# Three rotating buffers for the merged-half sums, with the sums spread over the gate stages; reordered output-projection prologue on all engines and the tensor engine's pair loop unrolled

A Trainium2 kernel in raw Bass, reviewed for correctness before it was run.

## The reference

~~~python
import jax, jax.numpy as jnp
from jax import lax
import numpy as np
D_MODEL = 2048
BATCH = 1
SEQ = 512
DEPTH = 1
CHUNK = 64
N_BRANCH = 4
BRANCH_W = D_MODEL // 4
GMLP_BLOCK = 128
GMLP_GROUPS = 4
GMLP_GW = BRANCH_W // GMLP_GROUPS
HEAD_DIM = 64
N_Q_HEADS = BRANCH_W // HEAD_DIM
N_KV_HEADS = 2
Q_PER_KV = N_Q_HEADS // N_KV_HEADS
WINDOW = 128
WIN_CHUNKS = WINDOW // CHUNK
POOL_WINDOWS = (2, 4, 8, 16)
POOL_GROUPS = 4
POOL_GW = BRANCH_W // POOL_GROUPS
POOL_OUT_GW = D_MODEL // POOL_GROUPS
CONV_W = 31
D_FF = -(-8 * D_MODEL // (3 * 256)) * 256
IN_A = 2 * BRANCH_W
IN_B_Q = N_Q_HEADS * HEAD_DIM
IN_B_KV = N_KV_HEADS * HEAD_DIM
IN_B = IN_B_Q + 2 * IN_B_KV
IN_C = BRANCH_W
IN_D = 2 * BRANCH_W
D_IN = IN_A + IN_B + IN_C + IN_D
NEG = float(np.finfo(np.float32).min)
kernel_name = "hybrid_gated_parallel_mixers_chunk_causal"
def rms_norm(x, g, eps=1e-6):
    xf = x.astype(jnp.float32)
    y = xf * lax.rsqrt(jnp.mean(xf * xf, axis=-1, keepdims=True) + eps)
    return (y * g.astype(jnp.float32)).astype(x.dtype)
def layer_norm(x, g, b, eps=1e-5):
    xf = x.astype(jnp.float32)
    mu = jnp.mean(xf, axis=-1, keepdims=True)
    var = jnp.mean(jnp.square(xf - mu), axis=-1, keepdims=True)
    y = (xf - mu) * lax.rsqrt(var + eps)
    return (y * g.astype(jnp.float32) + b.astype(jnp.float32)).astype(x.dtype)
def shift_chunks(t, s):
    if s == 0:
        return t
    return jnp.concatenate([jnp.zeros_like(t[:, :s]), t[:, :-s]], axis=1)
def gmlp_mixer(za, v_g, v_b, w_s, b_s):
    B, S, _ = za.shape
    z = jax.nn.gelu(za, approximate=False)
    u, v = z[..., :BRANCH_W], z[..., BRANCH_W:]
    v = layer_norm(v, v_g, v_b)
    vb = v.reshape(B, S // GMLP_BLOCK, GMLP_BLOCK, GMLP_GROUPS, GMLP_GW)
    pos_chunk = jnp.arange(GMLP_BLOCK) // CHUNK
    mask = pos_chunk[:, None] >= pos_chunk[None, :]
    ws = jnp.where(mask[None], w_s, 0.0)
    sv = jnp.einsum('gij,bnjgc->bnigc', ws, vb) + b_s.T[None, None, :, :, None]
    return u * sv.reshape(B, S, BRANCH_W)
def sliding_window_attention(q, k, v, sinks):
    B, S, _ = q.shape
    nC = S // CHUNK
    q = q.reshape(B, nC, CHUNK, N_KV_HEADS, Q_PER_KV, HEAD_DIM)
    k = k.reshape(B, nC, CHUNK, N_KV_HEADS, HEAD_DIM)
    v = v.reshape(B, nC, CHUNK, N_KV_HEADS, HEAD_DIM)
    shifts = range(WIN_CHUNKS - 1, -1, -1)
    kb = jnp.concatenate([shift_chunks(k, s) for s in shifts], axis=2)
    vb = jnp.concatenate([shift_chunks(v, s) for s in shifts], axis=2)
    scores = jnp.einsum('bnqkgd,bnjkd->bnkgqj', q, kb).astype(jnp.float32) * (HEAD_DIM ** -0.5)
    slot_shift = (WIN_CHUNKS - 1) - jnp.arange(WINDOW) // CHUNK
    valid = jnp.arange(nC)[:, None] >= slot_shift[None, :]
    scores = jnp.where(valid[None, :, None, None, None, :], scores, NEG)
    sink = jnp.broadcast_to(sinks.astype(jnp.float32).reshape(1, 1, N_KV_HEADS, Q_PER_KV, 1, 1),
                            scores.shape[:-1] + (1,))
    p = jax.nn.softmax(jnp.concatenate([scores, sink], axis=-1), axis=-1)[..., :WINDOW]
    o = jnp.einsum('bnkgqj,bnjkd->bnqkgd', p.astype(v.dtype), vb)
    return o.reshape(B, S, BRANCH_W)
def multiscale_pool(xc, w_map, scale):
    B, S, _ = xc.shape
    xg = xc.reshape(B, S, POOL_GROUPS, POOL_GW).astype(jnp.float32)
    cs = jnp.pad(jnp.cumsum(xg, axis=1), ((0, 0), (1, 0), (0, 0), (0, 0)))
    t = jnp.arange(S)
    outs = []
    for g, w in enumerate(POOL_WINDOWS):
        upper = cs[:, 1:, g]
        lower = jnp.pad(cs[:, :S + 1 - w, g], ((0, 0), (w - 1, 0), (0, 0)))
        cnt = jnp.minimum(t + 1, w).astype(jnp.float32)[None, :, None]
        outs.append((upper - lower) / cnt - xg[:, :, g])
    pooled = jnp.stack(outs, axis=2).astype(xc.dtype)
    y = jnp.einsum('bsgc,gcd->bsgd', pooled, w_map).reshape(B, S, D_MODEL)
    return y * scale
def conformer_conv(zd, w_dw, b_dw, ln_g, ln_b, w_pw):
    a, gate = zd[..., :BRANCH_W], zd[..., BRANCH_W:]
    y = a * jax.nn.sigmoid(gate)
    y = lax.conv_general_dilated(y, w_dw[:, None, :], window_strides=(1,),
                                 padding=[(CONV_W - 1, 0)],
                                 dimension_numbers=('NWC', 'WIO', 'NWC'),
                                 feature_group_count=BRANCH_W) + b_dw
    y = jax.nn.silu(layer_norm(y, ln_g, ln_b))
    return y @ w_pw
def setup_inputs(seed: int = 0) -> dict:
    key = jax.random.key(seed)
    ks = jax.random.split(key, 32)
    L, D = DEPTH, D_MODEL
    def nrm(k, shape, scale):
        return jax.random.normal(k, shape, jnp.float32) * scale
    def gain(k, shape):
        return 1.0 + nrm(k, shape, 0.05)
    return {
        "x": nrm(ks[0], (BATCH, SEQ, D), 1.0),
        "norm_mix_pre": gain(ks[1], (L, D)),
        "norm_mix_post": gain(ks[2], (L, D)),
        "norm_ffn_pre": gain(ks[3], (L, D)),
        "norm_ffn_post": gain(ks[4], (L, D)),
        "w_in": nrm(ks[5], (L, D, D_IN), D ** -0.5),
        "a_vnorm_g": gain(ks[6], (L, BRANCH_W)),
        "a_vnorm_b": nrm(ks[7], (L, BRANCH_W), 0.02),
        "a_w_s": nrm(ks[8], (L, GMLP_GROUPS, GMLP_BLOCK, GMLP_BLOCK), GMLP_BLOCK ** -0.5),
        "a_b_s": gain(ks[9], (L, GMLP_GROUPS, GMLP_BLOCK)),
        "a_w_out": nrm(ks[10], (L, BRANCH_W, D), BRANCH_W ** -0.5),
        "b_sinks": nrm(ks[11], (L, N_Q_HEADS), 0.5),
        "b_w_out": nrm(ks[12], (L, BRANCH_W, D), BRANCH_W ** -0.5),
        "c_w_map": nrm(ks[13], (L, POOL_GROUPS, POOL_GW, POOL_OUT_GW), POOL_GW ** -0.5),
        "c_scale": gain(ks[14], (L, D)),
        "d_w_dw": nrm(ks[15], (L, CONV_W, BRANCH_W), CONV_W ** -0.5),
        "d_b_dw": nrm(ks[16], (L, BRANCH_W), 0.02),
        "d_ln_g": gain(ks[17], (L, BRANCH_W)),
        "d_ln_b": nrm(ks[18], (L, BRANCH_W), 0.02),
        "d_w_out": nrm(ks[19], (L, BRANCH_W, D), BRANCH_W ** -0.5),
        "w_gate": nrm(ks[20], (L, N_BRANCH, D, D), D ** -0.5),
        "b_gate": nrm(ks[21], (L, N_BRANCH, D), 0.02),
        "w_o": nrm(ks[22], (L, D, D), D ** -0.5),
        "w_ffn_in": nrm(ks[23], (L, D, 2 * D_FF), D ** -0.5),
        "w_ffn_out": nrm(ks[24], (L, D_FF, D), D_FF ** -0.5),
    }
def reference(x, norm_mix_pre, norm_mix_post, norm_ffn_pre, norm_ffn_post, w_in,
              a_vnorm_g, a_vnorm_b, a_w_s, a_b_s, a_w_out, b_sinks, b_w_out,
              c_w_map, c_scale, d_w_dw, d_b_dw, d_ln_g, d_ln_b, d_w_out,
              w_gate, b_gate, w_o, w_ffn_in, w_ffn_out):
    o_b = IN_A
    o_c = o_b + IN_B
    o_d = o_c + IN_C
    for l in range(DEPTH):
        h = rms_norm(x, norm_mix_pre[l])
        z = h @ w_in[l]
        za, zb, zc, zd = z[..., :o_b], z[..., o_b:o_c], z[..., o_c:o_d], z[..., o_d:]
        q = zb[..., :IN_B_Q]
        k = zb[..., IN_B_Q:IN_B_Q + IN_B_KV]
        v = zb[..., IN_B_Q + IN_B_KV:]
        y_a = gmlp_mixer(za, a_vnorm_g[l], a_vnorm_b[l], a_w_s[l], a_b_s[l]) @ a_w_out[l]
        y_b = sliding_window_attention(q, k, v, b_sinks[l]) @ b_w_out[l]
        y_c = multiscale_pool(zc, c_w_map[l], c_scale[l])
        y_d = conformer_conv(zd, d_w_dw[l], d_b_dw[l], d_ln_g[l], d_ln_b[l], d_w_out[l])
        merged = jax.nn.sigmoid(h @ w_gate[l, 0] + b_gate[l, 0]) * y_a
        merged = merged + jax.nn.sigmoid(h @ w_gate[l, 1] + b_gate[l, 1]) * y_b
        merged = merged + jax.nn.sigmoid(h @ w_gate[l, 2] + b_gate[l, 2]) * y_c
        merged = merged + jax.nn.sigmoid(h @ w_gate[l, 3] + b_gate[l, 3]) * y_d
        x = x + rms_norm(merged @ w_o[l], norm_mix_post[l])
        h2 = rms_norm(x, norm_ffn_pre[l])
        gu = h2 @ w_ffn_in[l]
        f = (jax.nn.silu(gu[..., :D_FF]) * gu[..., D_FF:]) @ w_ffn_out[l]
        x = x + rms_norm(f, norm_ffn_post[l])
    return x
_drawn_inputs = setup_inputs
def setup_inputs(seed=0):
    import zlib
    import numpy as np
    out = dict(_drawn_inputs(seed))
    spreads = {}
    factors = {'a_vnorm_g': 3.343,
     'a_vnorm_b': 8.0,
     'a_b_s': 3.03,
     'b_sinks': 8.0,
     'd_b_dw': 3.766,
     'd_ln_g': 2.732,
     'd_ln_b': 8.0,
     'b_gate': 8.0}
    for name, (base, spread) in spreads.items():
        noise = np.random.default_rng([zlib.crc32(name.encode()), seed]).standard_normal(out[name].shape)
        drawn = base * np.exp(spread * noise) if base else spread * noise
        out[name] = __import__('jax').numpy.asarray(drawn.astype(out[name].dtype))
    for name, factor in factors.items():
        out[name] = (out[name] * factor).astype(out[name].dtype)
    return out
~~~

## The kernel before

This version passed the check below.

Parts that the change does not touch are left out, as marked.

~~~python
from contextlib import ExitStack
import numpy as np
import concourse.bass as bass
from concourse import mybir
F32 = mybir.dt.float32
F16 = mybir.dt.float16
I32 = mybir.dt.int32
ALU = mybir.AluOpType
ACT = mybir.ActivationFunctionType
AX = mybir.AxisListType
P = 128
D = 2048
S = 512
HS = S // 2
KT = D // P
KP = KT // 2
BW = 512
BT = BW // P
NB = S // P
DFF = 5632
FT = DFF // P
HD = 64
CONV_W = 31
POOL_WINDOWS = (2, 4, 8, 16)
CHUNK = 64
RMS_EPS, LN_EPS = 1e-6, 1e-5
MASKED = -1e30
DVE_PAIRS = (0, 1, 2)
PE_PAIRS = (3, 4, 5)
POOL_PAIRS = (6, 7)
PE_BANKS = (0, 1, 2, 3, 4, 7)
FFN_TURNS = 10
FFN_BANK = (0, 2, 4, 0)
WSCALE = 256.0
UNSCALE = 1.0 / WSCALE
UW = KP * P
STAGES, RING = 8, 4
SU = 7
N_IN = 13
PAIRS = KT // 2
C_D, C_B, C_AV, C_AU, C_C = 0, 4, 7, 9, 11
BRANCHES = (3, 1, 0, 2)
PLAIN_O, PLAIN_FFN = 2, 4
X_SIZES = (8, 8, 7, 7, 7, 7)
XU = 2 * len(X_SIZES)
U_G0 = 4 * N_IN
U_G = U_G0 + 4 * 5
GU = 4 * (SU + 1)
U_O = U_G + (PAIRS - 1) * GU
U_OS = U_O + 4 * PLAIN_O
U_F = U_OS + SU * (PAIRS - PLAIN_O)
U_E = U_F + 4
U_FS = U_F + 4 * PLAIN_FFN
U_X = U_FS + SU * (FT - PLAIN_FFN)
U_END = U_X + XU * PAIRS
CS_G, CS_O = 0, 4 * (PAIRS - 1)
CS_F = CS_O + PAIRS - PLAIN_O
E_G, E_O = N_IN, N_IN + 4
E_F = E_O + PAIRS
E_X = E_F + PLAIN_FFN
UNIT_AT, UNIT_W, UNIT_SUMS, FREED = [], [], [], []
# ... lines 62 to 93 left out
DONE = [u + 1 for u in range(U_END)]
for n, u in enumerate((0, 4, 1, 5, 2, 3, 6, 7)):
    DONE[U_F + u] = U_F + n + 1
V_PRE, V_POST, V_FPRE, V_FPOST, V_CS = 0, KT, 2 * KT, 3 * KT, 4 * KT
V_BG = 5 * KT
V_DW = V_BG + 4 * KT
V_DB = V_DW + CONV_W * BT
V_LG = V_DB + BT
V_LB = V_LG + BT
NV = V_LB + BT
R_VG, R_VB, R_BS, R_SK = 0, BW, 2 * BW, 3 * BW
NR = 3 * BW + 8
HALF0, HALF1 = slice(0, 64), slice(64, 128)
class Count:
# ... lines 108 to 112 left out
    def now(self):
        return self.n
def at(base, per_turn=0, turn=None):
    return base if turn is None else turn * per_turn + base
def block_program(nc, x, w_in, w_gate, w_branch, w_c, w_o, w_ffn_in, w_ffn_out, vecs_d, rows_d, ws_d,
                  out, x2_spill):
    with ExitStack() as ctx:
        def sb(name, shape, dt):
            return ctx.enter_context(nc.sbuf_tensor(name, shape, dt))
        def sem(name):
            return ctx.enter_context(nc.semaphore(name))
# ... lines 124 to 143 left out
        warm = sb("warm", [P, 1], F32)
        def view(region, start, n, dt, pattern=None, **sizes):
            v = region[:, start:start + n]
            if dt != F32:
                v = v.bitcast(dt)
            return v.rearrange(pattern, **sizes) if pattern else v
        H, O, E, X = 0, K2, 2 * K2, 2 * K2 + K2 // 2
        SET = "p (h r i l s) -> p h r i l s"
# ... lines 152 to 157 left out
        a_v = view(region_f, O, b2, F32, "p (k s) -> p k s", k=BT)
        key = view(region_f, O + 2 * b2, S, F32)
        val = view(region_f, O + 2 * b2 + S, S, F32)
        val_tok = view(region_f, O + 2 * b2 + 2 * S, S, F32, "p (m d) -> p m d", m=NB)
        glu = view(region_f, O + 3 * b2, b2, F32, "p (k s) -> p k s", k=BT)
        res = view(region_f, O, K2, F32, "p (k s) -> p k s", k=KT)
        rows = view(region_f, E, NR, F32)
        wst = view(region_f, E + NR, BT * P, F32, "p (g i) -> p g i", g=BT)
        mask = view(region_f, E + NR + BT * P, 2 * P, F32)
        E_UP = E + NR + BT * P + 2 * P
        acc = view(region_f, E_UP, 2 * S, F32, "p (t s) -> p t s", t=2)
        sig1_0 = view(region_f, E_UP + 2 * S, S, F32)
        t_m = view(region_f, E, 4 * S, F32, "p (u q s) -> p u q s", u=2, q=4)
        wq_e = view(region_f, E, K2 // 2, F16, "p (u l n) -> p u l n", u=4, l=2)
        x_in = view(region_f, X, K2, F32, "p (k s) -> p k s", k=KT)
        conv = view(region_f, X, b2, F32, "p (k s) -> p k s", k=BT)
        c_x = conv
        prob_t = view(region_f, X + b2, b2, F32, "p (u m q) -> p u m q", u=2, m=2)
        sig0_0 = view(region_f, X + b2 + HS, S, F32)
        t_h = view(region_f, X + b2 + 2 * S, 2 * S, F32, "p (q s) -> p q s", q=4)
        a_vn = view(region_f, X + 2 * b2, b2, F32, "p (m c) -> p m c", m=NB)
        a_u = view(region_f, X + 3 * b2, b2, F32, "p (k s) -> p k s", k=BT)
        merged = view(region_f, X, K2, F16, SET, **set_sizes)
        h2 = merged
        x2_late = view(region_f, X, K2, F32, "p (k s) -> p k s", k=KT)
# ... lines 183 to 195 left out
        psum = ctx.enter_context(nc.psum_tensor("psum", [P, 8, S], F32))
        rinv = psum[:, 6, :]
        Q1, Q2, Q3, Q4 = 4, 5, 2, 3
        Y_BANK = 6
# ... lines 200 to 236 left out
        act_step, dve_step, pool_step = sem("act_step"), sem("dve_step"), sem("pool_step")
        def tile_set(s, k):
            return s[:, :, k % 2, k // 2, :, :]
        block = ctx.enter_context(nc.Block())
        @block.sync
        def _(sp):
            def load(q, src, width=UW):
                if q >= STAGES:
                    sp.wait_ge(lo_ready, FREED[q - STAGES])
                sp.dma_start(stage[:, q % STAGES, 0:width], src).then_inc(landed[q % STAGES], 16)
            sp.dma_start(vecs[:, :], vecs_d).then_inc(vecs_landed, 16)
            for i in range(4):
# ... lines 249 to 265 left out
            for i in range(4 * PAIRS):
                if i == 8:
                    sp.wait_ge(unit_done, U_O)
                    for r in range(2):
                        sp.dma_start(res[:, 8 * r:8 * r + 8, :], x[:, 8 * r:8 * r + 8, :]).then_inc(res_landed[r], 16)
# ... lines 271 to 279 left out
            for p in range(PAIRS):
# ... lines 281 to 285 left out
                if p == 0:
                    sp.wait_ge(unit_done, U_X)
                    sp.wait_ge(x2_spilled, 64)
                    sp.dma_start(x2_late[:, 4:KT, :], x2_spill[:, 4:KT, :]).then_inc(x2_landed[0], 16)
            sp.wait_ge(lo_ready, FREED[q - 7])
            sp.dma_start(x2_first, x2_spill[:, 0:4, :]).then_inc(x2_landed[1], 16)
            def store(b):
                sp.dma_start(out[:, 2 * b:2 * b + 2, :], x2b(2 * b, 2)).then_inc(out_stored, 16)
            for by, i in ((y_out, 0), (y_act, 0), (y_out, 1), (y_pool, 0), (y_act, 1), (y_out, 2), (y_pool, 1), (y_act, 2)):
                sp.wait_ge(by, (2 if by is y_act else 1) * (i + 1))
                store((PE_PAIRS if by is y_act else POOL_PAIRS if by is y_pool else DVE_PAIRS)[i])
            sp.wait_ge(out_stored, 16 * PAIRS)
# ... lines 298 to 371 left out
        def _(act):
# ... lines 373 to 436 left out
            def heads_high(u):
# ... lines 438 to 440 left out
                nc.scalar.activation(b_out[half, :, 0, m * P:m * P + P],
                                     psum[half, 6, :].rearrange("p (k q) -> p k q", k=4), ACT.Copy).then_inc(b_hi, 1)
            def tasks(k):
                if k == 16:
                    act.wait_ge(centered, 1)
                    nc.scalar.activation(squares, conv[:, :, :], ACT.Square).then_inc(csq_ready, 1)
                if k == 15:
                    act.wait_ge(vt_done, 1)
                    nc.scalar.activation(val_tok[:, :, :], psum[:, 7, :].rearrange("p (m d) -> p m d", m=NB),
                                         ACT.Copy).then_inc(vt_ready, 1)
                if k == 17:
                    mean_root(psum[:, 6, :], BW, LN_EPS, var_done, 1, cstd_ready)
                if k == 18:
# ... lines 454 to 458 left out
                    act.wait_ge(silu_ready, BT)
                    nc.scalar.activation(d_out[:, :, 0, :], conv[:, :, :], ACT.Copy).then_inc(d_hi, 1)
                if 0 <= k - 17 < 8:
                    evict_prob_t(k - 17)
# ... lines 463 to 469 left out
                if k == 29:
                    act.wait_ge(au_ready, BT)
                    nc.scalar.activation(a_out[:, :, 0, :], a_u[:, :, :], ACT.Copy).then_inc(a_hi, 1)
                if k == 32:
                    act.wait_ge(win_used, BT)
                    nc.scalar.activation(c_out[:, :, 0, :], c_x[:, :, :], ACT.Copy).then_inc(c_hi, 1)
            def evictions(n):
                if n < C_B:
# ... lines 478 to 506 left out
            def t_high(i):
                act.wait_ge(t_made, i + 1)
                nc.scalar.activation(tset[:, :, i, 0, :], t_h, ACT.Copy).then_inc(t_hi, 1)
            def first_gate(j):
                b, u, k = BRANCHES[j], U_G0 + 5 * j, 2 * (N_IN + j)
# ... lines 512 to 515 left out
                if j == 1:
                    act.wait_ge(y_used, 2)
                elif j >= 2:
                    act.wait_ge(sig_used, 2 * (j - 1))
# ... lines 520 to 533 left out
            def merged_high(jj):
                act.wait_ge(merged_ready, jj + 1)
                for t in range(2):
                    nc.scalar.activation(merged[:, :, t, jj, 0, :], acc[:, t, :].rearrange("p (h s) -> p h s", h=2),
                                         ACT.Copy).then_inc(m_hi, 1)
            def keep_product(u, cs, i):
                act.wait_ge(unit_done, DONE[u])
                if cs >= 1:
                    act.wait_ge(c_read, 4 * (cs - 1) + (3, 4, 2)[i])
                nc.scalar.activation(copies[:, i, :], psum[:, Q1, 0:HS], ACT.Copy).then_inc(copied, 1)
            def gate(jj, j):
                b, u, cs = BRANCHES[j], U_G + GU * (jj - 1) + (SU + 1) * j, CS_G + 4 * (jj - 1) + j
# ... lines 546 to 557 left out
                act.wait_ge(c_read, 4 * cs + 2)
                nc.scalar.activation(cb[:, 1, :], cb[:, 1, :], ACT.Sigmoid, scale=UNSCALE, bias=vecs[:, col + 1:col + 2]).then_inc(sig_ready, 1)
                hi(u + 10)
                act.wait_ge(c_read, 4 * cs + 4)
                nc.scalar.activation(cb[:, 0, :], cb[:, 0, :], ACT.Sigmoid, scale=UNSCALE, bias=vecs[:, col:col + 1]).then_inc(sig_ready, 1)
                hi(u + 11)
            merged_high(0)
            for jj in range(1, PAIRS):
                for j in range(4):
                    gate(jj, j)
            def t_high_merged(i):
                act.wait_ge(t_made, KP + i + 1)
                nc.scalar.activation(tset[:, :, i, 0, :], t_m[:, i % 2, :, :], ACT.Copy).then_inc(t_hi, 1)
            t_high_merged(0)
            merged_high(PAIRS - 1)
            def norm_tile(u, dst, gain, j, sums):
                t = j % 2
                act.wait_ge(unit_done, DONE[u])
                if t == 0 and sums > 0:
                    act.wait_ge(osq_used, 2 * sums)
                nc.scalar.activation(squares[:, t, :], psum[:, t, :], ACT.Square, scale=UNSCALE).then_inc(osq_ready, 1)
                nc.scalar.activation(dst[:, j, :], psum[:, t, :], ACT.Copy,
                                     scale=vecs[:, gain + j:gain + j + 1]).then_inc(evicted1 if t else evicted0, 1)
            act.wait_ge(act_step, 1)
            load_sqrt_table()
            t_high_merged(1)
            t_high_merged(2)
            for c in range(PLAIN_O):
                u = U_O + 4 * c
                hi(u + 4)
                if c == 0:
                    t_high_merged(3)
                else:
                    t_high_merged(7)
                hi(u + 5)
                norm_tile(u + 1, mix, V_POST, 2 * c, c)
                if c == 0:
                    t_high_merged(4)
                hi(u + 6)
                if c == 0:
                    t_high_merged(5)
                hi(u + 7)
                norm_tile(u + 3, mix, V_POST, 2 * c + 1, c)
                if c == 0:
                    t_high_merged(6)
            def mixed(c, cs, t):
                j = 2 * c + t
                act.wait_ge(c_read, 4 * cs + (2 if t else 4))
                act.wait_ge(osq_used, 2 * c + 1 - t)
                nc.scalar.activation(o_square, cb[:, t, :], ACT.Square, scale=UNSCALE).then_inc(osq_ready, 1)
                nc.scalar.activation(mix[:, j, :], cb[:, t, :], ACT.Copy,
                                     scale=vecs[:, V_POST + j:V_POST + j + 1]).then_inc(evicted1 if t else evicted0, 1)
            def o_chunk(c):
                u, cs = U_OS + SU * (c - PLAIN_O), CS_O + c - PLAIN_O
                if c == PLAIN_O:
                    act.wait_ge(osq_used, 2 * PLAIN_O)
                keep_product(u, cs, 0)
                hi(u + 4)
                hi(u + 5)
                keep_product(u + 2, cs, 1)
                hi(u + 6)
                hi(u + 7)
                keep_product(u + 4, cs, 2)
                hi(u + 8)
                hi(u + 9)
                mixed(c, cs, 1)
                hi(u + 10)
                mixed(c, cs, 0)
            for c in range(PLAIN_O, PAIRS):
                o_chunk(c)
            act.wait_ge(m_lo, KT)
            act.wait_ge(t_lo, 2 * KP)
            hi(U_E)
            hi(U_E + 1)
            norm_root(1, psum[:, 7, 0:NB], osum_ready, 1)
            for b in range(PAIRS):
                for k in (2 * b, 2 * b + 1):
                    act.wait_ge(x2_ready, k + 1 if b == 0 else 2 * b + 2)
                    nc.scalar.activation(tile_set(h2, k)[:, :, 0, :], res[:, k, :].rearrange("p (h s) -> p h s", h=2),
                                         ACT.Copy, scale=vecs[:, V_FPRE + k:V_FPRE + k + 1]).then_inc(h_hi, 1)
                if b >= 2:
                    act.wait_ge(x2sq_used, b - 1)
                nc.scalar.activation(squares[:, 2 * (b % 2):2 * (b % 2) + 2, :], res[:, 2 * b:2 * b + 2, :],
# ... lines 641 to 646 left out
            def v_pair(i):
                if i >= 2:
                    act.wait_ge(t_lo, 2 * KP + i - 1)
                for k in (2 * i, 2 * i + 1):
                    nc.scalar.activation(t_ffn[:, i % 2, k % 2::2, :], res[:, k, :].rearrange("p (h s) -> p h s", h=2),
                                         ACT.Copy, scale=vecs[:, V_FPRE + k:V_FPRE + k + 1]).then_inc(v_made, 1)
            def t_high_ffn(i):
                act.wait_ge(t_made, 2 * KP + i + 1)
                nc.scalar.activation(tset[:, :, i, 0, :], t_ffn[:, i % 2, :, :], ACT.Copy).then_inc(t_hi, 1)
            def silu(j):
                act.wait_ge(f_gate, j + 1)
                nc.scalar.activation(cb[:, 0, :], cb[:, 0, :], ACT.Silu, scale=UNSCALE).then_inc(f_silu, 1)
            def f_high(j):
                act.wait_ge(f_ready, j + 1)
                nc.scalar.activation(f[:, j, 0, :], cb[:, 0, :], ACT.Copy).then_inc(f_hi, 1)
            u = U_E + 4
            hi(u + 2)
# ... lines 664 to 723 left out
            act.wait_ge(rinv_ready, 5)
            nc.scalar.activation(rinv_sb[:, :], psum[:, 5, :], ACT.Copy).then_inc(rinv_copied, 1)
            for i, bank in enumerate(PE_BANKS):
                act.wait_ge(y_sum, i + 1)
                nc.scalar.activation(x2b(2 * PE_PAIRS[0] + i, 1), psum[:, bank, :].unsqueeze(1), ACT.Copy).then_inc(y_act, 1)
        @block.vector
        def _(dve):
            step, adds = Count(), Count()
            V = nc.vector
            def lo(u):
# ... lines 734 to 741 left out
                V.scalar_tensor_tensor(out=slot[:, 1, 0:w], in0=stage[:, q % STAGES, 0:w], scalar=WSCALE,
                                       in1=slot[:, 0, 0:w], op0=ALU.mult, op1=ALU.subtract).then_inc(lo_ready, 1)
            def lo_chunk(n):
                slots = wq_t if n % 2 else wq
                dve.wait_ge(hi_ready, 4 * n + 4)
                V.scalar_tensor_tensor(out=slots[:, :, 1, :], in0=stage[:, 4 * (n % 2):4 * (n % 2) + 4, :], scalar=WSCALE,
                                       in1=slots[:, :, 0, :], op0=ALU.mult, op1=ALU.subtract).then_inc(lo_ready, 4)
            def quarters(u):
                return [stage[:, (UNIT_AT[u] + i) % STAGES, :] for i in range(4)]
            def make_s3(u, cs):
                a, c, d, b = quarters(u)
                for q in (UNIT_AT[u], UNIT_AT[u] + 1):
                    dve.wait_ge(landed[q % STAGES], 16 * (q // STAGES + 1))
                V.tensor_tensor(c, a, c, ALU.subtract).then_inc(sums_made, 1)
            def make_s2(u, cs):
                a, c, d, b = quarters(u)
                dve.wait_ge(lo_ready, u + 2)
                dve.wait_ge(sums_made, 4 * cs + 1)
                V.tensor_tensor(d, d, c, ALU.subtract).then_inc(sums_made, 1)
# ... lines 761 to 980 left out
            def merge(jj, j, y_unit, sigs):
                i = 2 * (4 * jj + j)
                dve.wait_ge(unit_done, DONE[y_unit])
                if j == 0 and jj >= 1:
                    dve.wait_ge(m_lo, 2 * jj)
                for t in range(2):
                    c = V_CS + 2 * jj + t
                    scale = vecs[:, c:c + 1] if BRANCHES[j] == 2 else UNSCALE
                    V.scalar_tensor_tensor(out=sigs[t] if j else acc[:, t, :], in0=psum[:, Y_BANK + t, :], scalar=scale,
                                           in1=sigs[t], op0=ALU.mult, op1=ALU.mult).then_inc(y_used, 1)
                if j == 0:
                    return
                for t in range(2):
                    dve.wait_ge(y_used, i + t + 1)
                    if adds.now():
                        dve.wait_ge(sig_used, adds.now())
# ... lines 997 to 999 left out
                    else:
                        ins.then_inc(sig_used, 1)
                        adds.up()
            def merged_low(jj):
                dve.wait_ge(merged_ready, jj + 1)
                for t in range(2):
                    dve.wait_ge(m_hi, 2 * jj + t + 1)
                    V.tensor_tensor(merged[:, :, t, jj, 1, :], acc[:, t, :].rearrange("p (h s) -> p h s", h=2),
                                    merged[:, :, t, jj, 0, :], ALU.subtract).then_inc(m_lo, 1)
            def h_sums(i):
                if i == 0:
                    dve.wait_ge(b_lo, 8)
                    dve.wait_ge(h_lo, KT)
                else:
                    dve.wait_ge(t_lo, i)
                V.tensor_tensor(t_h.rearrange("p (h r) s -> p h r s", h=2), h[:, :, :, i, 0, :], h[:, :, :, i, 1, :],
                                ALU.add).then_inc(dve_step, 1)
# ... lines 1017 to 1035 left out
                    h_sums(3 * j + 2)
                if j == 3:
                    make_s2(U_G, 0)
                    make_s1(U_G, 0)
                lo(B + 7)
                if j < 2:
                    t_low(3 * j + 2, t_h, 3 * j + 3)
                lo(B + 8)
                dve.wait_ge(evicted0, E_G + j + 1)
                dve.wait_ge(evicted1, E_G + j + 1)
                merge(0, j, B + 4, (sig0_0, sig1_0))
            def m_sums(i):
                t = t_m[:, i % 2]
                dve.wait_ge(m_lo, 2 * i + 2)
                if i >= 2:
                    dve.wait_ge(t_lo, KP + i - 1)
                V.tensor_tensor(t.rearrange("p (h r) s -> p h r s", h=2), merged[:, :, :, i, 0, :], merged[:, :, :, i, 1, :],
                                ALU.add).then_inc(dve_step, 1)
                dve.wait_ge(dve_step, step.up())
                sum_halves(t)
            def m_t_low(i):
                t_low(i, t_m[:, i % 2], KP + i + 1)
            def gate(jj, j):
                u, cs = U_G + GU * (jj - 1) + (SU + 1) * j, CS_G + 4 * (jj - 1) + j
                following = (u + SU + 1, cs + 1) if cs + 1 < CS_O else None
                lo(u + 4)
                if j == 0:
                    merged_low(jj - 1)
                lo(u + 5)
                make_s4(u, cs)
                lo(u + 6)
                if following:
                    make_s3(*following)
                lo(u + 7)
                dve.wait_ge(sig_used, adds.now())
                c22_c21(u, cs)
                lo(u + 8)
                c11(u, cs)
                lo(u + 9)
                if following:
                    make_s2(*following)
                c12(u, cs)
                if following:
                    make_s1(*following)
                else:
                    m_sums(0)
                lo(u + 10)
                if not following:
                    m_sums(1)
                lo(u + 11)
                dve.wait_ge(sig_ready, 2 * cs + 2)
                merge(jj, j, u + SU, (cb[:, 0, :], cb[:, 1, :]))
            for jj in range(1, PAIRS):
                for j in range(4):
                    gate(jj, j)
            m_t_low(0)
            merged_low(PAIRS - 1)
            for i in range(2, PAIRS):
                m_sums(i)
                m_t_low(i - 1)
                lo(U_O + 2 + i)
                if i == 6:
                    make_s3(U_OS, CS_O)
            make_s2(U_OS, CS_O)
            make_s1(U_OS, CS_O)
            m_t_low(PAIRS - 1)
            lo(U_OS + 2)
            lo(U_OS + 3)
            def o_chunk(c):
                u, cs = U_OS + SU * (c - PLAIN_O), CS_O + c - PLAIN_O
                following = (u + SU, cs + 1) if c + 1 < PAIRS else None
                lo(u + 4)
                lo(u + 5)
                make_s4(u, cs)
                lo(u + 6)
                if following:
                    make_s3(*following)
                lo(u + 7)
# ... lines 1114 to 1132 left out
            def add_mix(k, n):
# ... lines 1134 to 1138 left out
                dve.wait_ge(mix_scaled, scaled_mixes.up())
                V.tensor_tensor(res[:, some, :], res[:, some, :], mix[:, some, :], ALU.add).then_inc(x2_ready, n)
            add_mix(0, 1)
            add_mix(1, 1)
# ... lines 1143 to 1161 left out
            def evict_ffn(c):
                bank = FFN_BANK[c]
                u = U_F + 4 * c
                if c >= 1:
                    dve.wait_ge(f_lo, c)
                dve.wait_ge(unit_done, DONE[u + (3 if c < 2 else 1)])
                V.tensor_tensor(cb[:, 0, :], psum[:, bank, :], rinv_sb[:, :], ALU.mult).then_inc(f_gate, 1)
                dve.wait_ge(unit_done, DONE[u + 3])
                V.scalar_tensor_tensor(out=cb[:, 1, :], in0=psum[:, bank + 1, :], scalar=UNSCALE, in1=rinv_sb[:, :],
                                       op0=ALU.mult, op1=ALU.mult).then_inc(evicted1, 1)
# ... lines 1172 to 1274 left out
        def _(pe):
            mm = nc.tensor.matmul
            def three(bank, w, w_at, x_hi, x_lo, start, stop):
                to = psum[:, bank, :]
                if len(x_hi.shape) == 3:
                    to = to.rearrange("p (h s) -> p h s", h=2)
                mm(to, w[:, 0, w_at:w_at + P], x_hi, start=start, stop=False)
                mm(to, w[:, 0, w_at:w_at + P], x_lo, start=False, stop=False)
                return mm(to, w[:, 1, w_at:w_at + P], x_hi, start=False, stop=stop)
            def three_half(bank, w, w_at, x, start, stop):
                to = psum[:, bank, 0:HS]
                mm(to, w[:, 0, w_at:w_at + P], x[:, 0, :], start=start, stop=False, skip_group_check=True)
                mm(to, w[:, 0, w_at:w_at + P], x[:, 1, :], start=False, stop=False, skip_group_check=True)
                return mm(to, w[:, 1, w_at:w_at + P], x[:, 0, :], start=False, stop=stop, skip_group_check=True)
            def plain_tile(u, t, src, slots, ready=None, bank=0):
                for r in range(2):
                    pe.wait_ge(lo_ready, u + r + 1)
                    for i in range(KP):
                        if ready:
                            ready(r, i)
                        k = 2 * i + r
                        xk = tile_set(src, k)
                        last = three(bank + t, slots[:, (u + r) % RING], i * P, xk[:, :, 0, :], xk[:, :, 1, :], k == 0, k == KT - 1)
                    last.then_inc(unit_done, 1)
            def keep_clock(n):
                for _ in range(n):
                    mm(psum[:, 4, 0:P], ones[:, :], ident[:, :], start=True, stop=True)
            def gathered_sums(done):
                for m in range(NB):
                    last = mm(psum[:, 7, m:m + 1], std[:, m * P:m * P + P], ones[:, 0:1], start=True, stop=True)
                last.then_inc(done, 1)
            def spread(i, bank=6):
                pe.wait_ge(irms_ready, i + 1)
                for m in range(NB):
                    last = mm(psum[:, bank, m * P:m * P + P], irms[:, i, m:m + 1].to_broadcast([P, P]), ident[:, :],
                              start=True, stop=True)
                last.then_inc(rinv_ready, 1)
            def first_chunk():
                for k in range(KT):
                    if k % 4 == 0:
                        pe.wait_ge(lo_ready, k // 4 + 1)
                    pe.wait_ge(h_lo, k + 1)
                    xk = tile_set(h, k)
                    for t in range(2):
                        last = three(t, wq[:, k // 4], (2 * (k % 4) + t) * P, xk[:, :, 0, :], xk[:, :, 1, :], k == 0, k == KT - 1)
                    if k % 4 == 3:
                        last.then_inc(unit_done, 1)
            def first_ffn_chunks():
                pe.wait_ge(evicted0, E_F)
                pe.wait_ge(evicted1, E_F)
                for k, c in ([(k, c) for k in range(FFN_TURNS) for c in range(2)] +
# ... lines 1326 to 1328 left out
                    if k % 4 == 0:
                        pe.wait_ge(lo_ready, (U_E if c else U_F) + k // 4 + 1)
                    xk = tile_set(h2, k)
                    for t in range(2):
                        last = three(2 * c + t, (wq_e[:, k // 4] if c else wq[:, (U_F + k // 4) % RING]), (2 * (k % 4) + t) * P,
                                     xk[:, :, 0, :], xk[:, :, 1, :], k == 0, k == KT - 1)
                    if k % 4 == 3:
                        last.then_inc(unit_done, 1)
                    if k == KT - 1 and c == 0:
                        pe.wait_ge(x2sq_used, PAIRS)
# ... lines 1339 to 1401 left out
                        pe.wait_ge(av_used, m)
                    for i in range(BT):
                        last = nc.tensor.transpose(psum[:, 7, i * P:i * P + P], a_v[:, i, m * P:m * P + P], ident[:, :])
                    last.then_inc(av_done, 1)
                if k == 28:
                    pe.wait_ge(vn_ready, 1)
                    pe.wait_ge(wst_masked, 1)
                    pe.wait_ge(pt_ready, 8)
                    for g in range(BT):
                        for m in range(NB):
                            last = mm(psum[:, 2 + g, m * P:m * P + P], a_vn[:, m, g * P:g * P + P], wst[:, g, :], start=True, stop=True)
                    last.then_inc(sv_done, 1)
            def branch(u, j, g=None, turn=None):
                b = BRANCHES[j]
                src, kts = ((a_out, BT), (b_out, BT), (c_out, 1), (d_out, BT))[b]
                for t in range(2):
                    for k in range(kts):
                        if b == 2 and turn is not None:
                            xk = [src[:, bass.ds(at(g, 1, turn), 1), l, :].rearrange("p o s -> p (o s)") for l in range(2)]
                        else:
                            xk = [src[:, g if b == 2 else k, l, :] for l in range(2)]
                        last = three(Y_BANK + t, wq[:, u % RING], (2 * k + t) * P, xk[0], xk[1], k == 0, k == kts - 1)
                last.then_inc(unit_done, 1)
            def product(u, bank, x, start):
                for i in range(KP):
                    last = three_half(bank, wq[:, u % RING], i * P, x(i), start and i == 0, i == KP - 1)
                last.then_inc(unit_done, 1)
            def strassen(s, u, cs, first=False, units=0, chunks=0, turn=None):
                pe.wait_ge(lo_ready, at(u + 1, units, turn))
                if not first:
                    pe.wait_ge(copied, at(3 * cs, 3 * chunks, turn))
                product(u, Q1, lambda i: s[:, 1, 0, i], True)
                pe.wait_ge(lo_ready, at(u + 2, units, turn))
                if not first:
                    pe.wait_ge(c_read, at(4 * cs - 2, 4 * chunks, turn))
                product(u + 1, Q2, lambda i: tset[:, 3, i], True)
                pe.wait_ge(lo_ready, at(u + 3, units, turn))
                pe.wait_ge(copied, at(3 * cs + 1, 3 * chunks, turn))
                product(u + 2, Q1, lambda i: tset[:, 1, i], False)
                pe.wait_ge(lo_ready, at(u + 4, units, turn))
                if not first:
                    pe.wait_ge(c_read, at(4 * cs, 4 * chunks, turn))
                product(u + 3, Q3, lambda i: tset[:, 2, i], True)
                pe.wait_ge(lo_ready, at(u + 5, units, turn))
                pe.wait_ge(copied, at(3 * cs + 2, 3 * chunks, turn))
                product(u + 4, Q1, lambda i: tset[:, 0, i], False)
                pe.wait_ge(lo_ready, at(u + 6, units, turn))
                product(u + 5, Q4, lambda i: s[:, 1, 1, i], True)
                pe.wait_ge(lo_ready, at(u + 7, units, turn))
                pe.wait_ge(c_read, at(4 * cs + 1, 4 * chunks, turn))
                product(u + 6, Q3, lambda i: s[:, 0, 1, i], False)
            pe.wait_ge(consts_ready, 4)
# ... lines 1454 to 1470 left out
            for j in range(4):
# ... lines 1472 to 1475 left out
                pe.wait_ge(evicted1, E_G + j)
                plain_tile(u + 2, 1, h, wq)
                tasks(2 * n + 2)
                pe.wait_ge(lo_ready, u + 5)
                if j == 0:
                    pe.wait_ge(d_lo, 1)
                    pe.wait_ge(b_lo, 8)
                    pe.wait_ge(av_used, NB)
                else:
                    pe.wait_ge((b_lo, a_lo, c_lo)[j - 1], (8, 1, 1)[j - 1])
                    pe.wait_ge(y_used, 2 * j)
                branch(u + 4, j, 0)
            def pair_stage(jj, first=False, pairs=0, turn=None):
                for j in range(4):
                    u, cs = U_G + GU * (jj - 1) + (SU + 1) * j, CS_G + 4 * (jj - 1) + j
                    strassen(h, u, cs, first and j == 0, GU * pairs, 4 * pairs, turn)
                    pe.wait_ge(lo_ready, at(u + SU + 1, GU * pairs, turn))
                    pe.wait_ge(y_used, at(2 * (4 * jj + j), 8 * pairs, turn))
                    branch(u + SU, j, jj // 2, turn)
            pe.wait_ge(t_lo, KP)
            pair_stage(1, first=True)
            with pe.Fori(0, 3) as turn:
                pair_stage(2, False, 2, turn)
                pair_stage(3, False, 2, turn)
            def merged_tiles(r, i):
                if r == 0:
                    pe.wait_ge(m_lo, 2 * i + 2)
            for c in range(PLAIN_O):
                u = U_O + 4 * c
                pe.wait_ge(evicted0, E_O + c)
                plain_tile(u, 0, merged, wq, merged_tiles if c == 0 else None)
                pe.wait_ge(evicted1, E_O + c)
                plain_tile(u + 2, 1, merged, wq)
            pe.wait_ge(t_lo, 2 * KP)
            for c in range(PAIRS - PLAIN_O):
                strassen(merged, U_OS + SU * c, CS_O + c)
            keep_clock(8)
            pe.wait_ge(osq_used, 2 * PAIRS)
            gathered_sums(osum_ready)
            spread(1)
            keep_clock(12)
            first_ffn_chunks()
            for c in (2, 3):
# ... lines 1519 to 1522 left out
                plain_tile(u + 2, 1, h2, wq, bank=FFN_BANK[c])
            pe.wait_ge(t_lo, 3 * KP)
            pe.wait_ge(evicted1, E_F + 3)
            with pe.Fori(0, (FT - PLAIN_FFN) // 4) as turn:
                for c in range(4):
                    strassen(h2, U_FS + SU * c, CS_F + c, False, 4 * SU, 4, turn)
            with pe.Fori(0, PAIRS) as turn:
                for t in range(2):
                    pe.wait_ge(evicted1 if t else evicted0, at(E_X if t else E_F, 1, turn))
                    k = 0
                    for n, kts in enumerate(X_SIZES):
                        u = U_X + len(X_SIZES) * t + n
                        pe.wait_ge(lo_ready, at(u + 1, XU, turn))
                        pe.wait_ge(f_lo, k + kts)
                        for i in range(kts):
                            last = three(t, wq[:, u % RING], i * P, f[:, k, 0, :], f[:, k, 1, :], k == 0, k == FT - 1)
                            k += 1
                        last.then_inc(unit_done, 1)
            def bring_x2(i):
                mm(psum[:, PE_BANKS[i], :], ident[:, :], x2_late[:, 2 * PE_PAIRS[0] + i, :], start=True, stop=False)
# ... lines 1543 to 1554 left out
            for i, bank in enumerate(PE_BANKS):
                pe.wait_ge(y_scaled, 2 * (i // 2) + 2)
                mm(psum[:, bank, :], ident[:, :], ffn[:, 2 * PE_PAIRS[0] + i, :], start=False, stop=True).then_inc(y_sum, 1)
def _halves(w):
    w = w.reshape(KP, 2, P, -1, 2, P)
# ... lines 1560 to 1563 left out
STRASSEN_ORDER = [0, 2, 3, 1]
def kernel(**inputs):
# ... lines 1566 to 1604 left out
    args = [nc.dram_tensor(n, v.shape, mybir.dt.from_np(v.dtype), kind="ExternalInput").ap() for n, v in arrays.items()]
    out = nc.dram_tensor("out_t", (P, KT, S), F32, kind="ExternalOutput").ap()
    x2_spill = nc.dram_tensor("x2_spill", (P, KT, S), F32).ap()
# ... lines 1608 to 1612 left out
~~~

## The change

The change shortens the stretch between the last gate stage and the output projection. The half-sums of `merged` get three rotating buffers instead of two, so the vector engine can make sums 0 to 2 inside gate stages 3 to 5, and the scalar engine can round them as soon as the old `tset` is free. The first output tile walks `merged` pair by pair, so that it consumes each pair when it is ready. The last scaled eviction of each output chunk moves behind the next chunk's first product copy, and the tensor engine's loop over pairs is unrolled with static indices.

~~~diff
--- before.py
+++ after.py
@@ -166,9 +166,9 @@
         mask = view(region_f, E + NR + BT * P, 2 * P, F32)
         E_UP = E + NR + BT * P + 2 * P
         acc = view(region_f, E_UP, 2 * S, F32, "p (t s) -> p t s", t=2)
         sig1_0 = view(region_f, E_UP + 2 * S, S, F32)
-        t_m = view(region_f, E, 4 * S, F32, "p (u q s) -> p u q s", u=2, q=4)
+        t_m = [view(region_f, i, 2 * S, F32, "p (q s) -> p q s", q=4) for i in (E, E + 2 * S, E_UP + 2 * S)]
         wq_e = view(region_f, E, K2 // 2, F16, "p (u l n) -> p u l n", u=4, l=2)
         x_in = view(region_f, X, K2, F32, "p (k s) -> p k s", k=KT)
         conv = view(region_f, X, b2, F32, "p (k s) -> p k s", k=BT)
         c_x = conv
@@ -566,10 +566,12 @@
                 for j in range(4):
                     gate(jj, j)
             def t_high_merged(i):
                 act.wait_ge(t_made, KP + i + 1)
-                nc.scalar.activation(tset[:, :, i, 0, :], t_m[:, i % 2, :, :], ACT.Copy).then_inc(t_hi, 1)
-            t_high_merged(0)
+                nc.scalar.activation(tset[:, :, i, 0, :], t_m[i % 3], ACT.Copy).then_inc(t_hi, 1)
+            act.wait_ge(unit_done, DONE[U_O - 4])
+            for i in range(3):
+                t_high_merged(i)
             merged_high(PAIRS - 1)
             def norm_tile(u, dst, gain, j, sums):
                 t = j % 2
                 act.wait_ge(unit_done, DONE[u])
@@ -579,28 +581,26 @@
                 nc.scalar.activation(dst[:, j, :], psum[:, t, :], ACT.Copy,
                                      scale=vecs[:, gain + j:gain + j + 1]).then_inc(evicted1 if t else evicted0, 1)
             act.wait_ge(act_step, 1)
             load_sqrt_table()
-            t_high_merged(1)
-            t_high_merged(2)
-            for c in range(PLAIN_O):
-                u = U_O + 4 * c
-                hi(u + 4)
-                if c == 0:
-                    t_high_merged(3)
-                else:
-                    t_high_merged(7)
-                hi(u + 5)
-                norm_tile(u + 1, mix, V_POST, 2 * c, c)
-                if c == 0:
-                    t_high_merged(4)
-                hi(u + 6)
-                if c == 0:
-                    t_high_merged(5)
-                hi(u + 7)
-                norm_tile(u + 3, mix, V_POST, 2 * c + 1, c)
-                if c == 0:
-                    t_high_merged(6)
+            t_high_merged(3)
+            u = U_O
+            hi(u + 4)
+            t_high_merged(4)
+            hi(u + 5)
+            norm_tile(u + 1, mix, V_POST, 0, 0)
+            t_high_merged(5)
+            hi(u + 6)
+            t_high_merged(6)
+            hi(u + 7)
+            norm_tile(u + 3, mix, V_POST, 1, 0)
+            t_high_merged(7)
+            hi(u + 8)
+            hi(u + 9)
+            norm_tile(u + 5, mix, V_POST, 2, 1)
+            hi(u + 10)
+            hi(u + 11)
+            norm_tile(u + 7, mix, V_POST, 3, 1)
             def mixed(c, cs, t):
                 j = 2 * c + t
                 act.wait_ge(c_read, 4 * cs + (2 if t else 4))
                 act.wait_ge(osq_used, 2 * c + 1 - t)
@@ -611,8 +611,10 @@
                 u, cs = U_OS + SU * (c - PLAIN_O), CS_O + c - PLAIN_O
                 if c == PLAIN_O:
                     act.wait_ge(osq_used, 2 * PLAIN_O)
                 keep_product(u, cs, 0)
+                if c > PLAIN_O:
+                    mixed(c - 1, cs - 1, 0)
                 hi(u + 4)
                 hi(u + 5)
                 keep_product(u + 2, cs, 1)
                 hi(u + 6)
@@ -621,11 +623,11 @@
                 hi(u + 8)
                 hi(u + 9)
                 mixed(c, cs, 1)
                 hi(u + 10)
-                mixed(c, cs, 0)
             for c in range(PLAIN_O, PAIRS):
                 o_chunk(c)
+            mixed(PAIRS - 1, CS_F - 1, 0)
             act.wait_ge(m_lo, KT)
             act.wait_ge(t_lo, 2 * KP)
             hi(U_E)
             hi(U_E + 1)
@@ -1044,18 +1046,18 @@
                 dve.wait_ge(evicted0, E_G + j + 1)
                 dve.wait_ge(evicted1, E_G + j + 1)
                 merge(0, j, B + 4, (sig0_0, sig1_0))
             def m_sums(i):
-                t = t_m[:, i % 2]
+                t = t_m[i % 3]
                 dve.wait_ge(m_lo, 2 * i + 2)
-                if i >= 2:
-                    dve.wait_ge(t_lo, KP + i - 1)
+                if i >= 3:
+                    dve.wait_ge(t_lo, KP + i - 2)
                 V.tensor_tensor(t.rearrange("p (h r) s -> p h r s", h=2), merged[:, :, :, i, 0, :], merged[:, :, :, i, 1, :],
                                 ALU.add).then_inc(dve_step, 1)
                 dve.wait_ge(dve_step, step.up())
                 sum_halves(t)
             def m_t_low(i):
-                t_low(i, t_m[:, i % 2], KP + i + 1)
+                t_low(i, t_m[i % 3], KP + i + 1)
             def gate(jj, j):
                 u, cs = U_G + GU * (jj - 1) + (SU + 1) * j, CS_G + 4 * (jj - 1) + j
                 following = (u + SU + 1, cs + 1) if cs + 1 < CS_O else None
                 lo(u + 4)
@@ -1076,30 +1078,40 @@
                     make_s2(*following)
                 c12(u, cs)
                 if following:
                     make_s1(*following)
-                else:
-                    m_sums(0)
                 lo(u + 10)
-                if not following:
-                    m_sums(1)
+                if j == 1 and 3 <= jj < 6:
+                    m_sums(jj - 3)
                 lo(u + 11)
                 dve.wait_ge(sig_ready, 2 * cs + 2)
                 merge(jj, j, u + SU, (cb[:, 0, :], cb[:, 1, :]))
             for jj in range(1, PAIRS):
                 for j in range(4):
                     gate(jj, j)
+            merged_low(PAIRS - 1)
             m_t_low(0)
-            merged_low(PAIRS - 1)
-            for i in range(2, PAIRS):
-                m_sums(i)
-                m_t_low(i - 1)
-                lo(U_O + 2 + i)
-                if i == 6:
-                    make_s3(U_OS, CS_O)
+            m_sums(3)
+            m_t_low(1)
+            m_sums(4)
+            m_t_low(2)
+            lo(U_O + 4)
+            m_sums(5)
+            m_t_low(3)
+            lo(U_O + 5)
+            m_sums(6)
+            m_t_low(4)
+            lo(U_O + 6)
+            m_sums(7)
+            m_t_low(5)
+            lo(U_O + 7)
+            make_s3(U_OS, CS_O)
+            m_t_low(6)
+            lo(U_OS)
+            m_t_low(7)
+            lo(U_OS + 1)
             make_s2(U_OS, CS_O)
             make_s1(U_OS, CS_O)
-            m_t_low(PAIRS - 1)
             lo(U_OS + 2)
             lo(U_OS + 3)
             def o_chunk(c):
                 u, cs = U_OS + SU * (c - PLAIN_O), CS_O + c - PLAIN_O
@@ -1285,18 +1297,25 @@
                 to = psum[:, bank, 0:HS]
                 mm(to, w[:, 0, w_at:w_at + P], x[:, 0, :], start=start, stop=False, skip_group_check=True)
                 mm(to, w[:, 0, w_at:w_at + P], x[:, 1, :], start=False, stop=False, skip_group_check=True)
                 return mm(to, w[:, 1, w_at:w_at + P], x[:, 0, :], start=False, stop=stop, skip_group_check=True)
-            def plain_tile(u, t, src, slots, ready=None, bank=0):
+            def plain_tile(u, t, src, slots, bank=0):
                 for r in range(2):
                     pe.wait_ge(lo_ready, u + r + 1)
                     for i in range(KP):
-                        if ready:
-                            ready(r, i)
                         k = 2 * i + r
                         xk = tile_set(src, k)
                         last = three(bank + t, slots[:, (u + r) % RING], i * P, xk[:, :, 0, :], xk[:, :, 1, :], k == 0, k == KT - 1)
                     last.then_inc(unit_done, 1)
+            def first_o_tile():
+                pe.wait_ge(lo_ready, U_O + 2)
+                for i in range(KP):
+                    pe.wait_ge(m_lo, 2 * i + 2)
+                    for r in range(2):
+                        xk = tile_set(merged, 2 * i + r)
+                        last = three(0, wq[:, (U_O + r) % RING], i * P, xk[:, :, 0, :], xk[:, :, 1, :], i + r == 0, i + r == KP)
+                        if i == KP - 1:
+                            last.then_inc(unit_done, 1)
             def keep_clock(n):
                 for _ in range(n):
                     mm(psum[:, 4, 0:P], ones[:, :], ident[:, :], start=True, stop=True)
             def gathered_sums(done):
@@ -1410,18 +1429,15 @@
                     for g in range(BT):
                         for m in range(NB):
                             last = mm(psum[:, 2 + g, m * P:m * P + P], a_vn[:, m, g * P:g * P + P], wst[:, g, :], start=True, stop=True)
                     last.then_inc(sv_done, 1)
-            def branch(u, j, g=None, turn=None):
+            def branch(u, j, g):
                 b = BRANCHES[j]
                 src, kts = ((a_out, BT), (b_out, BT), (c_out, 1), (d_out, BT))[b]
                 for t in range(2):
                     for k in range(kts):
-                        if b == 2 and turn is not None:
-                            xk = [src[:, bass.ds(at(g, 1, turn), 1), l, :].rearrange("p o s -> p (o s)") for l in range(2)]
-                        else:
-                            xk = [src[:, g if b == 2 else k, l, :] for l in range(2)]
-                        last = three(Y_BANK + t, wq[:, u % RING], (2 * k + t) * P, xk[0], xk[1], k == 0, k == kts - 1)
+                        x_hi, x_lo = (src[:, g if b == 2 else k, l, :] for l in range(2))
+                        last = three(Y_BANK + t, wq[:, u % RING], (2 * k + t) * P, x_hi, x_lo, k == 0, k == kts - 1)
                 last.then_inc(unit_done, 1)
             def product(u, bank, x, start):
                 for i in range(KP):
                     last = three_half(bank, wq[:, u % RING], i * P, x(i), start and i == 0, i == KP - 1)
@@ -1484,27 +1500,26 @@
                 else:
                     pe.wait_ge((b_lo, a_lo, c_lo)[j - 1], (8, 1, 1)[j - 1])
                     pe.wait_ge(y_used, 2 * j)
                 branch(u + 4, j, 0)
-            def pair_stage(jj, first=False, pairs=0, turn=None):
+            def pair_stage(jj, first=False):
                 for j in range(4):
                     u, cs = U_G + GU * (jj - 1) + (SU + 1) * j, CS_G + 4 * (jj - 1) + j
-                    strassen(h, u, cs, first and j == 0, GU * pairs, 4 * pairs, turn)
-                    pe.wait_ge(lo_ready, at(u + SU + 1, GU * pairs, turn))
-                    pe.wait_ge(y_used, at(2 * (4 * jj + j), 8 * pairs, turn))
-                    branch(u + SU, j, jj // 2, turn)
+                    strassen(h, u, cs, first and j == 0)
+                    pe.wait_ge(lo_ready, u + SU + 1)
+                    pe.wait_ge(y_used, 2 * (4 * jj + j))
+                    branch(u + SU, j, jj // 2)
             pe.wait_ge(t_lo, KP)
             pair_stage(1, first=True)
-            with pe.Fori(0, 3) as turn:
-                pair_stage(2, False, 2, turn)
-                pair_stage(3, False, 2, turn)
-            def merged_tiles(r, i):
-                if r == 0:
-                    pe.wait_ge(m_lo, 2 * i + 2)
+            for jj in range(2, PAIRS):
+                pair_stage(jj)
             for c in range(PLAIN_O):
                 u = U_O + 4 * c
                 pe.wait_ge(evicted0, E_O + c)
-                plain_tile(u, 0, merged, wq, merged_tiles if c == 0 else None)
+                if c == 0:
+                    first_o_tile()
+                else:
+                    plain_tile(u, 0, merged, wq)
                 pe.wait_ge(evicted1, E_O + c)
                 plain_tile(u + 2, 1, merged, wq)
             pe.wait_ge(t_lo, 2 * KP)
             for c in range(PAIRS - PLAIN_O):
~~~

## The check

The check is the build for the chip, then a run in the instruction-level simulator with its race detector on. The run must end, and the outputs must be finite and agree with the reference within bounds. The ways it can end:

A. it passes
B. a data race: two accesses to the same memory (SBUF, PSUM or DRAM) that nothing orders, a PSUM bank conflict among them
C. a semaphore race: a wait that different increments can meet, or an increment or clear that is not ordered with a wait and can change what the wait sees
D. deadlock or hang: instructions wait on each other for ever, whether the build finds the cycle, the simulator stops, or the run times out
E. NaN or inf turns up in an output or on the way
F. wrong values: finite, but they differ from the reference by more than the check allows
G. a read of memory that was never written or still holds another tile's data, or an access out of bounds
H. the build refuses the kernel: no space, an operand or instruction that the hardware rules do not allow, or a check of the builder such as low-precision accumulation
I. the chip stops the program with an error

## The review, before the run

**Addresses of the new `t_m` (least trusted).** `res` and `x_in` are `[P, 16, 512]` views of K2 floats, so K2 = 8192. The E region is therefore K2/2 = 4096 floats long, and X = E + 4096.
- NR = 1544, so `E_UP = E + 1544 + 512 + 256 = E + 2312`.
- `acc` covers E+2312..E+3336, and `sig1_0` covers E+3336..E+3848.
- Each new buffer is 2*S = 1024 floats. The first two cover E..E+2048, over the dead `rows` and `wst`.
- The third starts at `E_UP + 2 * S` = E+3336 and ends at E+4360, which is 264 floats past X.

`merged = view(region_f, X, K2, F16, SET, ...)` begins at X and is live. Its first 528 halfwords are `merged[:, 0, 0, 0, 0:2, :]` (tile 0, first half, high and low) and 16 columns of pair 1's high part. `t_m[2]` elements 760..1023, which are all of q=3 and eight columns of q=2, land there.

**When it bites.** `m_sums(2)` runs in gate stage jj=5, long after `merged_high(0)` and `merged_low(0)`. Those writes are ordered before it (`m_hi`, `m_lo`), so this overwrite is not itself a race. It replaces valid fp16 data with fp32 words.

`first_o_tile` then waits for `lo_ready >= U_O + 2` and `m_lo >= 2`, and reads pair 0 first. The low halfword of an fp32 sum has nearly random bits 10..14, so about 1 in 32 such halfwords has fp16 exponent 31, almost always a NaN. With 128 partitions x 264 words, that is about a thousand NaNs. A matmul contracts over partitions, so an even column of the first half stays clean with chance (31/32)^128, about 2%. PSUM bank 0 takes NaN at the first matmuls of `U_O`.

**Race from the same overlap, later.** `m_sums(5)` writes `t_m[2]` again after `lo(U_O + 4)`. Through the ring slot that orders it at most after the tile of `U_O`. `plain_tile(u + 2, 1, merged, wq)` needs only `lo_ready` `U_O+3` and `U_O+4`, both already given, and it reads tile 0. Nothing orders that read against the write. The NaN in the first output tile comes earlier in the run. If neither the operands nor the results of matmuls are checked for NaN, this race may be reported first.

**Checked and found safe.**
- Rotation: `m_sums(i)` waits for `t_lo >= KP + i - 2`, so the old reader `m_t_low(i-3)` is done. That also covers `t_hi`.
- `tset` reuse: `act.wait_ge(unit_done, DONE[U_O - 4])` follows the last gate product that reads `tset` (unit u+4 of the last stage).
- Deadlock: `t_high_merged(0..2)` need sums made in stages 3 to 5. `merged_high(7)` follows them, then `merged_low(7)`. `lo(U_O+4..7)` and the `hi` calls alternate without a cycle.
- `m_sums(0..2)` wait for `m_lo` 2, 4 and 6, already reached at jj = 3, 4 and 5.
- `first_o_tile`: start is only at i+r == 0. Stop `i + r == KP` is met only at i=7, r=1. Two increments keep `unit_done` in step.
- `make_s3(U_OS)` now precedes `lo(U_OS)`, as in the steady stages. `make_s2` still follows `lo(U_OS + 1)`.
- `mixed(c - 1, cs - 1, 0)` keeps the t=1, t=0 order of `osq_used`. The next chunk's first product needs nothing from it. The vector engine's guard on `cb[:, 0, :]` is in omitted lines and gets modest trust.
- The unrolled `pair_stage` gives the same counts as the loop, and `jj // 2` matches the former group index.

**Numerics.** The remaining reordering of sums within the first tile is harmless.

Chances: A 2%, B 35%, C 1%, D 3%, E 50%, F 7%, G 1%, H 1%, I 0%.

Forecast: E

## The result

The version produced NaN or inf.

~~~text
NonfiniteError: region_f has 512 nan elements, 0.78125%
~~~

## The repair

A later version passed the same check. Against the failing version:

~~~diff
--- before.py
+++ after.py
@@ -159,21 +159,21 @@
         key = view(region_f, O + 2 * b2, S, F32)
         val = view(region_f, O + 2 * b2 + S, S, F32)
         val_tok = view(region_f, O + 2 * b2 + 2 * S, S, F32, "p (m d) -> p m d", m=NB)
         glu = view(region_f, O + 3 * b2, b2, F32, "p (k s) -> p k s", k=BT)
         res = view(region_f, O, K2, F32, "p (k s) -> p k s", k=KT)
         rows = view(region_f, E, NR, F32)
         wst = view(region_f, E + NR, BT * P, F32, "p (g i) -> p g i", g=BT)
         mask = view(region_f, E + NR + BT * P, 2 * P, F32)
         E_UP = E + NR + BT * P + 2 * P
-        acc = view(region_f, E_UP, 2 * S, F32, "p (t s) -> p t s", t=2)
-        sig1_0 = view(region_f, E_UP + 2 * S, S, F32)
-        t_m = [view(region_f, i, 2 * S, F32, "p (q s) -> p q s", q=4) for i in (E, E + 2 * S, E_UP + 2 * S)]
+        sig1_0 = view(region_f, E_UP, S, F32)
+        acc = view(region_f, E + 6 * S, 2 * S, F32, "p (t s) -> p t s", t=2)
+        t_m = [view(region_f, i, 2 * S, F32, "p (q s) -> p q s", q=4) for i in (E, E + 2 * S, E + 4 * S)]
         wq_e = view(region_f, E, K2 // 2, F16, "p (u l n) -> p u l n", u=4, l=2)
         x_in = view(region_f, X, K2, F32, "p (k s) -> p k s", k=KT)
         conv = view(region_f, X, b2, F32, "p (k s) -> p k s", k=BT)
         c_x = conv
         prob_t = view(region_f, X + b2, b2, F32, "p (u m q) -> p u m q", u=2, m=2)
         sig0_0 = view(region_f, X + b2 + HS, S, F32)
         t_h = view(region_f, X + b2 + 2 * S, 2 * S, F32, "p (q s) -> p q s", q=4)
         a_vn = view(region_f, X + 2 * b2, b2, F32, "p (m c) -> p m c", m=NB)
         a_u = view(region_f, X + 3 * b2, b2, F32, "p (k s) -> p k s", k=BT)
~~~

## Why

**The fault.** The line that causes it is the new `t_m = [view(region_f, i, 2 * S, F32, ...) for i in (E, E + 2 * S, E_UP + 2 * S)]`. `res` has `KT` = 16 tiles of `S` = 512 floats, so K2 = 8192. `H, O, E, X = 0, K2, 2 * K2, 2 * K2 + K2 // 2` then gives X = E + 4096.

`E_UP` is E + 1544 + 512 + 256 = E + 2312. The third buffer starts at E + 3336 and is 1024 floats long, so it ends at E + 4360, which is 264 floats past X. `merged` begins at X and is live until the output projection has read it. The old `t_m` had 4 * S = 2048 floats at E and ended far below.

**Order of events.** `merged_high(0)` and `merged_low(0)` fill pair 0. `m_sums(0)` reads pair 0 in gate stage jj = 3. `m_sums(2)`, in jj = 5, writes `t_m[2]` and puts fp32 words over the first 528 fp16 places of `merged`. By the SET order "(h r i l s)" these are:
- pair 0, h = 0, r = 0, high part, 256 places;
- the low part of the same block, 256 places;
- 16 places of pair 1's high part.

The next reader is `first_o_tile`, whose first `three` takes `xk[:, :, 0, :]` for k = 0.

**The message's numbers.** That operand is [128, 2, 256], or 65536 fp16 elements of `region_f`. Half of them (h = 0) are overwritten. Half of those, 16384, are low halves of fp32 words.

If the bits there are spread evenly, 1 in 32 low halves has fp16 exponent 31, and all but 1 in 1024 of those are NaN. That predicts about 512, or 1/128 = 0.78125%. The tool reports 512 and 0.78125%.

A check on a [128, 512] result after the matmul fits worse. One NaN in a contraction spoils its whole output column, and nearly every even column of the first half would be hit, so the count would be near 16384. The matmul operand is therefore the likely place of the report, though the message names no instruction.

**The repair.** It lays the region out again. The three `t_m` buffers take E, E + 1024 and E + 2048, ending at E + 3072. `acc` moves to `E + 6 * S`, so it runs from E + 3072 to E + 4096, which is exactly X. `sig1_0` moves to `E_UP`, E + 2312 to E + 2824.

The move of `t_m[2]` removes the fault. The move of `acc` is needed because its old place, E + 2312 to E + 3336, would meet the new third buffer. `sig1_0` must leave E + 3336, which `acc` now covers. It overlaps `t_m[2]` in address, but `sig1_0` serves the first gates (jj = 0) and `t_m[2]` is first written in jj = 5.

This is a cure: `merged` is no longer written by the sums. The shown hunk is a layout change alone, so the reordering of the engines, `first_o_tile`, the moved `mixed` and the unrolled `pair_stage` stand unchanged and were not the fault. The place of `m_sums(2)` in stage jj = 5 set when the overwrite came, not where it landed.

**Not settled.** The bit pattern of the overwritten words is inferred, since `sum_halves` is among the lines left out. Whether the race described in the review, `m_sums(5)` writing the same bytes while `plain_tile(u + 2, 1, merged, wq)` reads them, would have been reported is not run. The same relocation removes that overlap too.

## On a chip

It would do harm on a chip as well: the vector engine's fp32 write replaces live fp16 data of `merged`, and the matmuls of the plain output tiles then take NaNs and wrong finite values into the output projection. This rests on the addresses in the code; no run on a chip is shown.

## The review in hindsight

The review was right in both letter and cause. The deciding step was turning every `view` of the E region into an interval and comparing its end with the next region's start: "The third starts at `E_UP + 2 * S` = E+3336 and ends at E+4360, which is 264 floats past X." It then checked the order of events, found the overwrite itself ordered, and so kept NaN ahead of a race. Its 1 in 32 rate agrees with the reported count.

One point is incomplete: "PSUM bank 0 takes NaN at the first matmuls of `U_O`" places the first symptom in the result, while the message names `region_f`. Applying the same rate to the [128, 2, 256] operand would have predicted 512 of 65536 there, before any PSUM write.

## What to carry to other kernels

When a change adds a buffer to a hand-laid region, compute the end of every view in it, and compare it with the start of the next region and with whatever is live there. A start that is free says nothing about the end. Semaphores can order such an overwrite perfectly, so that no race precedes the bad read and the first sign may be NaN. Where fp32 words land on fp16 data, about 1 in 32 low halves reads as NaN if their bits are spread evenly, so a reported fraction can help to identify which operand was hit.
